# A change to a kernel

A Trainium2 kernel in Tile for eight cores. Each change is traced through the code before it is run; then its result is given, and at the end why.

## The inputs

From the reference program:

~~~python
D_MODEL = 1024
BATCH = 1
SEQ = 512
DEPTH = 1
MLA_HEADS = 8
MLA_Q_RANK = 384
MLA_KV_RANK = 256
MLA_NOPE = 64
MLA_ROPE = 32
MLA_V = 64
ROPE_BASE = 10000.0
DIFF_HEADS = 4
DIFF_D = 64
IN_SPLITS = (MLA_Q_RANK, MLA_KV_RANK, MLA_ROPE,
             2 * DIFF_HEADS * DIFF_D, 2 * DIFF_HEADS * DIFF_D, DIFF_HEADS * 2 * DIFF_D)
IN_WIDTH = sum(IN_SPLITS)
IN_OFFSETS = tuple(int(v) for v in np.cumsum(IN_SPLITS)[:-1])
REL_BUCKETS = 32
REL_MAX_DIST = 128
MEM_LEN = 256
MEM_HEADS = 4
MEM_HEAD_DIM = D_MODEL // MEM_HEADS
D_FF = 2816
Q_BLOCK = 128
ALPHA = (2.0 * DEPTH) ** 0.25
BETA = (8.0 * DEPTH) ** -0.25
LN_EPS = 1e-5
RMS_EPS = 1e-6
kernel_name = "hybrid_mla_diffattn_macaron_deepnorm"
~~~

The reference program's inputs, by name, type and shape, before any split over the cores:

~~~text
x: bfloat16 [1, 512, 1024]
mem: bfloat16 [1, 256, 1024]
rel_bias: bfloat16 [32, 8]
ffn1_w1: bfloat16 [1, 1024, 2816]
ffn1_w3: bfloat16 [1, 1024, 2816]
ffn1_w2: bfloat16 [1, 2816, 1024]
ln1_g: bfloat16 [1, 1024]
ln1_b: bfloat16 [1, 1024]
w_in: bfloat16 [1, 1024, 2208]
q_norm_g: bfloat16 [1, 384]
kv_norm_g: bfloat16 [1, 256]
w_q_b: bfloat16 [1, 384, 768]
w_kv_b: bfloat16 [1, 256, 1024]
lam_q1: bfloat16 [1, 64]
lam_k1: bfloat16 [1, 64]
lam_q2: bfloat16 [1, 64]
lam_k2: bfloat16 [1, 64]
diff_norm_g: bfloat16 [1, 128]
w_gate: bfloat16 [1, 1024, 2048]
b_gate: bfloat16 [1, 2048]
w_up_mla: bfloat16 [1, 512, 1024]
w_up_diff: bfloat16 [1, 512, 1024]
w_o: bfloat16 [1, 1024, 1024]
ln2_g: bfloat16 [1, 1024]
ln2_b: bfloat16 [1, 1024]
mem_w_q: bfloat16 [1, 1024, 1024]
mem_w_kv: bfloat16 [1, 1024, 2048]
mem_w_o: bfloat16 [1, 1024, 1024]
ln3_g: bfloat16 [1, 1024]
ln3_b: bfloat16 [1, 1024]
ffn2_w1: bfloat16 [1, 1024, 2816]
ffn2_w3: bfloat16 [1, 1024, 2816]
ffn2_w2: bfloat16 [1, 2816, 1024]
ln4_g: bfloat16 [1, 1024]
ln4_b: bfloat16 [1, 1024]
~~~

## The kernel

This version passes the check below. Parts that the changes do not touch are left out, as marked.

~~~python
import math
import numpy as np
import concourse.bass as bass
from concourse import mybir
from concourse.replica_groups import get_dma_mask_from_physical, logical_to_physical_core_id
BF = mybir.dt.bfloat16
F16 = mybir.dt.float16
F32 = mybir.dt.float32
ALU = mybir.AluOpType
ACTF = mybir.ActivationFunctionType
AX = mybir.AxisListType
GROUPS = [list(range(8))]
SHARD = ("core_a", "core_b", "hbm")
ALPHA = 2.0 ** 0.25
NEG = -1e30
def input_shard_spec():
    return {
        "rel_bias": (None, SHARD),
        "ffn1_w1": (None, None, SHARD),
        "ffn1_w3": (None, None, SHARD),
        "ffn1_w2": (None, SHARD, None),
        "ffn2_w1": (None, None, SHARD),
# ... lines 23 to 29 left out
def _bucket(n):
    n = np.maximum(n, 0)
    nf = np.maximum(n, 1).astype(np.float32)
    large = 16 + (np.log(nf / np.float32(16)) / np.float32(math.log(128 / 16)) * np.float32(16)).astype(np.int32)
    large = np.minimum(large, 31)
    return np.where(n < 16, n, large)
# ... lines 36 to 60 left out
def kernel(tc, ins, outs):
# ... lines 62 to 71 left out
    def gate(dmas, after):
        for d in dmas:
            tc.add_manual_dep(d.ins, after.ins.name,
                              mybir.DependencyInfo(mybir.DependencyClass.Sync, mybir.DependencyReason.DATA), reason="prefetch window")
    with (
        tc.sbuf_pool(name="sb", bufs=1) as sb,
        tc.psum_pool(name="ps", bufs=1) as ps,
        tc.tile_pool(name="dr", bufs=1, space=bass.MemoryType.DRAM) as dr,
        tc.manual_schedule(),
    ):
        def st(name, shape, dt, tag=None):
            return sb.tile(shape, dt, name=name, tag=tag or name)
        def pt(name, shape, bank, dt=F32):
            return ps.tile(shape, dt, name=name, tag=f"bank{bank}")
        def kk(j):
            return j // 2 + 4 * (j % 2)
# ... lines 88 to 92 left out
        def ffn_tiles(pfx):
            w13 = st(pfx + "_w13", [128, 8, 2, 352], BF, tag="w13")
            w2 = st(pfx + "_w2", [128, 3, 1024], BF, tag="w2")
            vs = [ins[f"{pfx}_w{i}"][0].rearrange("(k p) f -> p k f", p=128) for i in (1, 3)]
            return w13, w2, vs, ins[pfx + "_w2"][0]
# ... lines 98 to 135 left out
        gdr = dr.tile([1, 640], BF, name="gdr")
        hank = st("hank", [128, 512], BF)
        g0 = gdr[:]
        def bias_table():
            for i in range(2):
                gps = pt(f"gps{i}", [1, 320], 6 + i)
                pe.matmul(gps[:], lhsT=relb[:], rhs=ohb[:, i * 320:(i + 1) * 320], start=True, stop=True)
                dve.tensor_copy(gsb[:, i * 320:(i + 1) * 320], gps[:])
            sp.dma_start(out=gdr[:], in_=gsb[:])
            base_loads()
# ... lines 146 to 156 left out
        def base_loads():
            sp.dma_start(out=xown[0:64, :], in_=x_rows[:, 0:512])
            sp.dma_start(out=xown[64:128, :], in_=x_rows[:, 512:1024])
            for k0 in range(0, 8, 2):
                sp.dma_start(out=winc[:, k0:k0 + 2, :], in_=win_v[:, k0:k0 + 2, 0:672])
            sp.dma_start(out=hank[:], in_=bass.AP(tensor=g0.tensor, offset=g0.offset, ap=[[1, 128], [1, 512]]))
            sp.dma_start(out=rkt[64:128, :], in_=c_rk[bass.ds(pid * 64, 64), :])
            sp.dma_start(out=part[:], in_=c_par[bass.ds(pid, 1), :, :].rearrange("o p t -> (o p) t"))
            sp.dma_start(out=wqk[:, :, 0:64], in_=win_v[:, :, bass.ds(pid * 64 + 672, 64)])
            sp.dma_start(out=wqk[:, :, 64:128], in_=win_v[:, :, bass.ds(pid * 64 + 1184, 64)])
        paced = []
        def bulk(out_ap, in_ap, after=None, pace=True):
            d = sp.dma_start(out=out_ap, in_=in_ap)
            if pace and len(paced) >= 3:
                gate([d], paced[-3])
            if after is not None:
                gate([d], after)
            paced.append(d)
# ... lines 175 to 197 left out
        def x_chunk(k):
            tp = pt(f"xtp{k}", [128, 4, 128], 6 + k % 2, BF)
            for t in range(4):
                pe.transpose(tp[:, t, :], xs[:, t, k * 128:(k + 1) * 128], idb[:])
            src = tp[:].rearrange("p t c -> p (t c)")
            if k % 2 == 0:
                dve.tensor_copy(xT[:, k, :], src)
            else:
                act.copy(xT[:, k, :], src)
        LANDED = ((0, 0, 256), (1, 0, 128), (1, 128, 256))
        HB = ((4, 1), (0, 4), (5, 3))
        PIECES = ((0, 256), (256, 128), (384, 128))
        def receivers(nm):
            return [st(f"{nm}rcv{q}", [128, 8, w], BF, tag=f"rcv{q}") for q, (_, w) in enumerate(PIECES)]
        MS = ((0, 128), (128, 128), (256, 96))
        def tails(name, tag):
            t = st(name, [128, 8 * 192 + 256], BF, tag=tag)
            return t[:, 0:1536].rearrange("p (k c) -> p k c", k=8), t[:, 1536:1792]
        def pack(eng, tail, w13, k0):
            k = slice(k0, k0 + 2)
            for o, n, d in ((256, 64, 0), (320, 32, 128)):
                eng.tensor_copy(tail[:, k, d:d + 2 * n].rearrange("p k (i c) -> p k i c", i=2), w13[:, k, :, o:o + n])
        def ffn(rhs, w13, w2, nm, cc, sems, rcv, tail, tail_silu, before=None):
            hp = [[pt(f"{nm}h{m}{i}", [128, 256 if (m, i) == (2, 1) else 512], 2 * m + i) for i in range(2)] for m in range(3)]
            for ks in (range(0, 4), range(4, 8)):
                order = [(k, m) for k in ks for m in range(3)] if ks[0] == 0 else [(k, m) for m in (2, 0, 1) for k in ks]
                for k, m in order:
                    if before is not None:
                        before(k, m)
                    o, n = MS[m]
                    j = k if nm == "f1" else (4, 0, 1, 2, 3, 5, 6, 7)[k]
                    w = k if nm == "f1" else kk(j)
                    if m == 2:
                        pe.matmul(hp[2][0][:], lhsT=tail[:, w, 0:128], rhs=rhs(j), start=k == 0, stop=k == 7)
                        for kt in range(8) if k == 7 else ():
                            jt = kt if nm == "f1" else (4, 0, 1, 2, 3, 5, 6, 7)[kt]
                            for h in range(2):
                                half_rhs = rhs(jt)[:, h * 256:h * 256 + 256] if nm == "f1" else rhs(jt)[:, 4 * h:4 * h + 4, :]
                                pe.matmul(hp[2][1][h * 64:(h + 1) * 64, :], lhsT=tail[:, kt if nm == "f1" else kk(jt), 128:192], rhs=half_rhs,
                                          start=kt == 0, stop=kt == 7)
                        continue
# ... lines 239 to 256 left out
            for q, (c0, w) in enumerate(PIECES):
                snd = st(f"{nm}snd{q}", [128, 8, w], BF, tag=f"snd{q}")
                per = min(512 // w, 4)
                for g in range(0, 8 // per, 2):
                    ops = [pt(f"{nm}o{q}{g + e}", [128, per, w], (6, 7, 0, 1)[g + e] if q == 0 else ((2, 3), (6, 7))[q - 1][e]) for e in range(2)]
                    for ms in ((0, 2), (1,)):
                        for e, op in enumerate(ops):
                            for s in range(per):
                                t0 = (per * (g + e) + s) * 64
                                for m in ms:
                                    n = MS[m][1]
                                    for h in range(2):
                                        pe.matmul(op[h * 64:(h + 1) * 64, s, :], lhsT=aT[0:n, m, t0:t0 + 64],
                                                  rhs=w2[0:n, m, h * 512 + c0:h * 512 + c0 + w],
                                                  start=m == 0 and s == 0, stop=m == 1, skip_group_check=True)
                    for e, op in enumerate(ops):
                        dst = snd[:, per * (g + e):per * (g + e + 1), :]
                        if e == 0:
                            act.activation(dst, op[:], ACTF.Copy, scale=0.5)
                        else:
                            evac = dve.tensor_scalar(out=dst, in0=op[:], scalar1=0.5, scalar2=None, op0=ALU.mult)
                inc = cc.remote_dma_broadcast_einops(rcv[q][:], snd[:], remote_sem=sems[q], rearrange="R p S f -> S p R f")
# ... lines 279 to 287 left out
        def keep_warm(n):
            if n:
                wps = pt(f"wps{warm_count[0]}", [128, 512], 0)
                warm_count[0] += 1
                for _ in range(n):
                    pe.matmul(wps[:], lhsT=idb[:], rhs=warm[:], start=True, stop=True)
# ... lines 294 to 313 left out
            def finish():
                dve.reciprocal(out=rstd[:], in_=std[:])
            return mean, rstd, finish
        def table(func):
            wsil = st(f"tab{len(tabs)}", [128, 1], F32, tag="tab")
            tabs.append(0)
            act.activation(wsil[:], ones1[:], func)
# ... lines 321 to 323 left out
        def ln_T(ys, nm, gi, bi, fill=None, **kw):
# ... lines 325 to 342 left out
            for j in (4, 7, 5, 6):
                k = kk(j)
                src, g, o = tps[(1, 1, 2, 3)[j - 4]][:, (j == 5) * 64:(j == 5) * 64 + 64], gT[:, gi + k:gi + k + 1], gT[:, bi + k:bi + k + 1]
                if j == 7:
                    dve.tensor_scalar(out=hT[:, j, :], in0=src, scalar1=g, scalar2=o, op0=ALU.mult, op1=ALU.add)
                else:
                    op = act.activation(hT[:, j, :], src, ACTF.Identity, bias=o, scale=g)
            hT_ops.append(op)
# ... lines 351 to 354 left out
        def residual(yt, hT, start=True):
            for q in range(2):
                for b in (2 * q, 2 * q + 1):
                    for a in range(2):
                        for h in range(2):
                            pe.matmul(yt[q][h * 64:(h + 1) * 64, (b % 2) * 128:(b % 2) * 128 + 128],
                                      lhsT=hT[:, 2 * b + h, :], rhs=alh[:, a, :],
                                      start=start and b % 2 == 0 and a == 0, stop=False, skip_group_check=True)
        def reduce8(yt, rcv, pieces=range(len(PIECES)), start=False):
            for q in pieces:
                c0, w = PIECES[q]
                for r in range(8):
                    pe.matmul(yt[c0 // 256][:, c0 % 256:c0 % 256 + w], lhsT=idb[:], rhs=rcv[q][:, r, :], start=start and r == 0 and c0 % 256 == 0, stop=r == 7, skip_group_check=True)
        gT = st("gT", [128, 56], F32)
        bgh = st("bgh", [128, 2], F32)
# ... lines 370 to 372 left out
        def side():
            gtp = pt("gtp", [128, 56], 4, BF)
            pe.transpose(gtp[:], gvec[:], idb[0:56, 0:56])
            dve.tensor_copy(gT[:], gtp[:])
            dve.tensor_scalar(out=dgs[:], in0=gT[:, grow["diff_norm_g"]:grow["diff_norm_g"] + 1], scalar1=0.4, scalar2=None, op0=ALU.mult)
            dve.tensor_scalar(out=bgh[:], in0=gT[:, 54:56], scalar1=0.5, scalar2=None, op0=ALU.mult)
            dve.tensor_tensor(out=lt[:, 0, :], in0=lamv[:, 0, :], in1=lamv[:, 1, :], op=ALU.mult)
            dve.tensor_tensor(out=lt[:, 1, :], in0=lamv[:, 2, :], in1=lamv[:, 3, :], op=ALU.mult)
            dve.tensor_reduce(out=ls[:], in_=lt[:], op=ALU.add, axis=AX.X)
        def x_ahead(k, m):
            if (k, m) == (4, 0):
                bias_table()
            if k == 8:
                side()
                return
            if m == (0 if k < 4 else 2):
                for c in ((0, 1) if k == 0 else (k + 1, k + 2) if k in (1, 3, 5) else ()):
                    x_chunk(c)
            if (k, m) in ((0, 0), (2, 0), (3, 1), (4, 2)):
                pack(dve, w13ta, w13a, {0: 0, 2: 2, 3: 4, 4: 6}[k])
# ... lines 393 to 398 left out
        def hAj(j):
            return hA[j // 4][:, :, j % 4, :]
        def send_h(cc, dst, hT, sems):
            for i, (j0, d) in enumerate(dst):
                n = d.shape[2]
                inc = cc.remote_dma_broadcast_einops(d.rearrange("p r j t -> p r (j t)"),
                                                     hT[:, j0:j0 + n, :].rearrange("p j t -> p (j t)"),
                                                     remote_sem=sems[i], repeat="R p f -> S p R f")
                cc.wait_inc(sems[i], inc, acquire=[d])
# ... lines 408 to 418 left out
            def mem_turn(bank, t, k0, n):
                tp = pt(f"mtp{bank}", [128, n, 128], bank, BF)
                for k in range(n):
                    pe.transpose(tp[:, k, :], mems[:, t, (k0 + k) * 128:(k0 + k + 1) * 128], idb[:])
                return mT[:, k0:k0 + n, t * 128:(t + 1) * 128], tp[:]
# ... lines 424 to 440 left out
            def mem_evac():
                act.copy(*late[0])
                dve.tensor_copy(*late[1])
            def mem_rest():
                mem_ps.append(mem_values())
            def mem_values():
                mvp = pt("mvp", [128, 2, 128], 1)
                for t in range(2):
                    for k in range(8):
                        pe.matmul(mvp[:, t, :], lhsT=mT[:, k, t * 128:(t + 1) * 128], rhs=wmv[:, k, :], start=k == 0, stop=k == 7)
                return mvp
            mkp_ = []
            def mem_keys(ks):
                if not mkp_:
                    mkp_.append(pt("mkp", [128, 256], 0))
                mkp = mkp_[0]
                for k in ks:
                    pe.matmul(mkp[:], lhsT=wmk[:, k, :], rhs=mT[:, k, :], start=k == 0, stop=k == 7)
            mem_ps = []
            h1T = ln_T(y1, "l1", grow["ln1_g"], grow["ln1_b"], (mem_evac, mem_rest), cols=LANDED)
            mem_keys(range(8))
            act.copy(mkv[:, 256:512], mem_ps[0][:].rearrange("p a b -> p (a b)"))
            act.copy(mkv[:, 0:256], mkp_[0][:])
            send_h(cc, ((0, hA[0]), (4, hA[1])), h1T, cc.sems[3:5])
            for k in (1, 2):
                bulk(wu[:, k, :], wu_v[0][:, k, :], hT_ops[-1], False)
            cpa = pt("cpa", [128, 384], 2)
            cpb = pt("cpb", [128, 384], 3)
            for j in range(8):
                pe.matmul(cpa[0:64, 0:384], lhsT=h1T[:, j, :], rhs=winc[:, kk(j), 0:384], start=j == 0, stop=j == 7)
                pe.matmul(cpb[64:128, 0:288], lhsT=h1T[:, j, :], rhs=winc[:, kk(j), 384:672], start=j == 0, stop=j == 7)
            wq = st("wq", [128, 3, 128], F16)
            wk = st("wk", [128, 2, 128], F16)
            for b in range(3):
                g = gT[:, grow["q_norm_g"] + b:grow["q_norm_g"] + b + 1]
                dve.tensor_scalar(out=wq[:, b, 0:96], in0=wqb[:, b, :], scalar1=g, scalar2=None, op0=ALU.mult)
                dve.tensor_scalar(out=wq[:, b, 96:112], in0=wqb[:, b, 80:96], scalar1=g, scalar2=None, op0=ALU.mult)
                dve.tensor_scalar(out=wq[:, b, 112:128], in0=wqb[:, b, 64:80], scalar1=g, scalar2=None, op0=ALU.mult)
            for b in range(2):
                g = gT[:, grow["kv_norm_g"] + b:grow["kv_norm_g"] + b + 1]
                dve.tensor_scalar(out=wk[:, b, :], in0=wkvb[:, b, :], scalar1=g, scalar2=None, op0=ALU.mult)
            wkm = st("wkm", [128, 2, 128], F16)
            for b in range(2):
                for i in range(2):
                    dve.tensor_scalar(out=wkm[:, b, i * 64:i * 64 + 64], in0=wk[:, b, 64:128], scalar1=part[:, i:i + 1], scalar2=None, op0=ALU.mult)
            scr = st("scr", [128, 384], BF)
            ss = st("ss", [128, 1], F32)
            act.activation(scr[64:128, 0:256], cpb[64:128, 0:256], ACTF.Square, scale=256 ** -0.5, accum_out=ss[64:128, :])
            act.activation(scr[0:64, :], cpa[0:64, :], ACTF.Square, scale=384 ** -0.5, accum_out=ss[0:64, :])
            cstd = st("cstd", [128, 1], F32)
            act.activation(cstd[:], ss[:], ACTF.Sqrt, bias=epsv[:, 2:3], scale=1.0)
            cn = st("cn", [128, 384], F16)
            dve.memset(cn[64:128, 256:320], 0.0)
            kr1 = st("kr1", [128, 32], F32)
            kr2 = st("kr2", [128, 32], F32)
            dve.tensor_tensor(out=kr1[64:128, :], in0=cpb[64:128, 256:288], in1=rkt[64:128, 0:32], op=ALU.mult)
            dve.tensor_tensor(out=kr2[64:128, 0:16], in0=cpb[64:128, 272:288], in1=rkt[64:128, 32:48], op=ALU.mult)
            dve.tensor_tensor(out=kr2[64:128, 16:32], in0=cpb[64:128, 256:272], in1=rkt[64:128, 48:64], op=ALU.mult)
            for i in range(2):
                pool_e.tensor_tensor(out=cn[64:128, 320 + 32 * i:352 + 32 * i], in0=kr1[64:128, :], in1=kr2[64:128, :], op=ALU.add)
            rc = st("rc", [128, 1], F32)
            dve.reciprocal(out=rc[:], in_=cstd[:])
            dve.tensor_scalar(out=cn[0:64, 0:384], in0=cpa[0:64, 0:384], scalar1=rc[0:64, :], scalar2=None, op0=ALU.mult)
            act.activation(cn[64:128, 0:256], cpb[64:128, 0:256], ACTF.Copy, scale=rc[64:128, :])
            act.activation(le[:], ls[:], ACTF.Exp)
            keep_warm(2)
            qps = pt("qps", [128, 512], 6)
            kps = pt("kps", [128, 512], 7)
            def diff_qk(js):
                for j in js:
                    pe.matmul(qps[0:64, :], lhsT=wqk[:, kk(j), 0:64], rhs=hAj(j), start=j == 0, stop=j == 7)
                    pe.matmul(kps[64:128, :], lhsT=wqk[:, kk(j), 64:128], rhs=hAj(j), start=j == 0, stop=j == 7)
            diff_qk(range(0, 5))
            ctp = pt("ctp", [128, 3, 128], 1, F16)
            for b in range(3):
                pe.transpose(ctp[:, b, :], cn[:, b * 128:(b + 1) * 128], idh[:])
            cT = st("cT", [128, 384], F16)
            c_sent = dve.tensor_copy(cT[:], ctp[:].rearrange("p a b -> p (a b)"))
            inc = cc.remote_dma_broadcast_einops(cA[:].rearrange("p r j t -> p r (j t)"), cT[:],
                                                 remote_sem=cc.sems[5], repeat="R p f -> S p R f")
            cc.wait_inc(cc.sems[5], inc, acquire=[cA[:]])
            inc = cc.remote_dma_broadcast_einops(kvA[:], mkv[:], remote_sem=cc.sems[6], repeat="R p f -> S p R f")
            cc.wait_inc(cc.sems[6], inc, acquire=[kvA[:]])
        nlam = st("nlam", [128, 1], F32)
        dve.scalar_tensor_tensor(out=nlam[:], in0=le[:, 1:2], scalar=-0.2, in1=le[:, 0:1], op0=ALU.add, op1=ALU.subtract)
        g4 = st("g4", [128, 2, 512], BF)
        for k in range(3, 8):
            bulk(wu[:, k, :], wu_v[k // 4][:, k % 4, :], c_sent)
        wo = st("wo", [128, 8, 1024], BF, tag="wg0")
        for k in range(5):
            bulk(wo[:, k, :], sq_v["w_o"][:, k, :])
        wmq = st("wmq", [128, 8, 1024], BF, tag="wg1")
        w13b, w2b, vs, v2 = ffn_tiles("ffn2")
        g_sent_ = []
        def load_ffn2():
            for k0 in range(0, 8, 2):
                for i in range(2):
                    bulk(w13b[:, k0:k0 + 2, i, :], vs[i][:, k0:k0 + 2, :], g_sent_[0], False)
        S_BANKS = (4, 5, 0)
        class Unit:
            def __init__(self, n_, nm, i, qT, kT, vv, extra, dst, obank):
                self.idx, self.nm, self.i, self.qT, self.kT, self.vv, self.extra, self.dst, self.obank = n_, nm + str(i), i, qT, kT, vv, extra, dst, obank
                self.n = (i + 1) * 128
            def scores(self):
                i, n = self.i, self.n
                self.s = pt(self.nm + "s", [128, 512], S_BANKS[self.idx % 3])
                pe.matmul(self.s[:, 0:n], lhsT=self.qT[:, i * 128:(i + 1) * 128], rhs=self.kT[:, 0:n], start=True, stop=False, skip_group_check=True)
                self.extra(self.s, i, n)
            def peak(self):
                n = self.n
                self.m = st(self.nm + "nm", [128, 1], F32, tag=f"nm{self.idx % 3}")
                dve.tensor_reduce(out=self.m[:], in_=self.s[:, 0:n], op=ALU.max, axis=AX.X, negate=True)
            def soft(self):
                n = self.n
                self.p = st(self.nm + "p", [128, 512], F16, tag=f"p{self.idx % 3}")
                self.l = st(self.nm + "l", [128, 1], F32, tag=f"l{self.idx % 3}")
                act.activation(self.p[:, 0:n], self.s[:, 0:n], ACTF.Exp, bias=self.m[:], scale=1.0, accum_out=self.l[:])
            def invert(self):
                self.rl = st(self.nm + "rl", [128, 1], F32, tag=f"rl{self.idx % 2}")
                dve.reciprocal(out=self.rl[:], in_=self.l[:])
            def rescale(self):
                self.invert()
                self.spread()
            def spread(self):
                self.dg = st(self.nm + "dg", [128, 128], F16, tag=f"dg{self.idx % 2}")
                dve.tensor_scalar(out=self.dg[:], in0=idh[:], scalar1=self.rl[:], scalar2=None, op0=ALU.mult)
            def turn(self):
                self.tp = pt(self.nm + "tp", [128, 512], 6 + self.idx % 2)
                for b in range(self.i + 1):
                    pe.matmul(self.tp[:, b * 128:(b + 1) * 128], lhsT=self.p[:, b * 128:(b + 1) * 128], rhs=self.dg[:], start=True, stop=True)
            def flip(self):
                self.pT = st(self.nm + "pT", [128, 512], F16, tag=f"pT{self.idx % 2}")
                if self.i == 2 and self.idx >= 4:
                    act.copy(self.pT[:, 0:self.n], self.tp[:, 0:self.n])
                else:
                    dve.tensor_copy(self.pT[:, 0:self.n], self.tp[:, 0:self.n])
            def out(self):
                i = self.i
                op = pt(self.nm + "o", [128, 128], self.obank)
                for b in range(i + 1):
                    pe.matmul(op[:], lhsT=self.vv[:, b, :], rhs=self.pT[:, b * 128:(b + 1) * 128], start=b == 0, stop=b == i)
                o_ops.append(act.copy(self.dst[:, 2 * i:2 * i + 2, :].rearrange("p s t -> p (s t)"), op[:]))
        o_ops = []
        diff_qk(range(5, 8))
        act.copy(dk[0:64, :], kps[64:128, :])
        for c in (slice(384, 512), slice(0, 384)):
            dve.tensor_scalar(out=dq[0:64, c], in0=qps[0:64, c], scalar1=0.125, scalar2=None, op0=ALU.mult)
        vps = pt("vps", [128, 4, 128], 1)
        def values(ts):
            for t in ts:
                for j in range(8):
                    for h in range(2):
                        pe.matmul(vps[h * 64:(h + 1) * 64, t, :], lhsT=hA[j // 4][:, 2 * t + h, j % 4, :], rhs=wvd[:, kk(j), :], start=j == 0, stop=j == 7)
        values((0, 1))
        vD = st("vD", [128, 4, 128], F16)
        oD = st("oD", [128, 8, 64], F16)
        rD = st("rD", [128, 8, 64], F16)
        oM = st("oM", [128, 8, 64], F16)
        rM = st("rM", [128, 8, 64], F16)
        mq = st("mq", [128, 512], F16)
        mk = st("mk", [128, 512], F16)
        vM = st("vM", [128, 4, 128], F16)
        def diff_bias(sp_, i, n):
            pe.matmul(sp_[:, 0:n], lhsT=jb, rhs=hank[:, 512 - n:512], start=False, stop=True, skip_group_check=True)
        def causal(sp_, i, n):
            pe.matmul(sp_[:, i * 128:n], lhsT=idb[:], rhs=mkb, start=False, stop=True, skip_group_check=True)
        def mla_qk():
            pool_e.tensor_copy(mk[64:128, :].rearrange("p (r t) -> p r t", r=8), cA[64:128, :, 5, :])
            U[0].rescale()
            U[0].turn()
            qp = [pt(f"qp{i}", [128, 512], (2, 7)[i]) for i in range(2)]
            for b in range(3):
                for i in range(2):
                    r = slice(64 * i, 64 * i + 64)
                    pe.matmul(qp[i][r, :], lhsT=wq[:, b, r], rhs=cA[:, :, 2 * b, :], start=b == 0, stop=b == 2)
            kp = pt("kp", [128, 512], 3)
            for b in range(2):
                pe.matmul(kp[:], lhsT=wk[:, b, :], rhs=cA[:, :, 2 * b + 1, :], start=b == 0, stop=b == 1)
            return qp, kp
        def mla_v():
            vmp = pt("vmp", [128, 4, 128], 1)
            for t in range(4):
                for b in range(2):
                    for h in range(2):
                        pe.matmul(vmp[h * 64:(h + 1) * 64, t, :], lhsT=cA[:, 2 * t + h, 2 * b + 1, :], rhs=wkm[:, b, :], start=b == 0, stop=b == 1)
            return vmp
        units = [Unit(e, "d", i, dq, dk, vD, diff_bias, oD, 3) for e, i in enumerate((3, 2, 1, 0))]
        units += [Unit(4 + e, "m", i, mq, mk, vM, causal, oM, (1, 2, 1, 2)[e]) for e, i in enumerate((3, 2, 1, 0))]
        od = st("od", [128, 4, 64], F32)
        hBt = st("hB", [128, 4096], F16, tag="winc")
        hB = {}
        for j0, n in HB:
            hB[j0] = hBt[:, j0 * 512:(j0 + n) * 512].rearrange("p (r j t) -> p r j t", r=8, j=n)
        def hBj(j):
            j0 = 0 if j < 4 else 4 if j == 4 else 5
            return hB[j0][:, :, j - j0, :]
        rcv2 = receivers("f2")
        rG = st("rG", [128, 2, 8, 64], F16)
        with tc.collective(replica_groups=GROUPS, shared_outs=[rD[:], rM[:], hBt[:], oA[:], rG[:]] + [r[:] for r in rcv2], sems=13) as cc:
            U = units
            N = len(U)
            for e in range(3):
                U[e].scores()
                if e < 2:
                    U[e].peak()
                    U[e].soft()
            values((2, 3))
            sG = st("sG", [128, 2, 8, 64], F16)
            gps_ = {}
            g_ops = []
            todo = [(g, j) for g in range(2) for j in range(8)]
            def gate_part(n):
                for _ in range(n):
                    g, j = todo.pop(0)
                    if j == 0:
                        gps_[g] = pt(f"gate{g}", [128, 512], 2 + g)
                    pe.matmul(gps_[g][:], lhsT=wgs[:, kk(j), g * 128:(g + 1) * 128], rhs=hAj(j), start=j == 0, stop=j == 7)
                    if j == 7:
                        g_ops.append(act.activation(sG[:, g], gps_[g][:].rearrange("p (r t) -> p r t", r=8), ACTF.Tanh, bias=bgh[:, g:g + 1], scale=0.5))
                    if j == 7 and g == 1:
                        send_gate(1)
            def send_gate(g):
                g_sem = cc.sems[(11, 9)[g]]
                inc = cc.remote_dma_broadcast_einops(rG[:, g], sG[:, g], remote_sem=g_sem, rearrange="R p S f -> S p R f")
                cc.wait_inc(g_sem, inc, acquire=[rG[:, g]])
            qp, kp = mla_qk()
            act.copy(vD[:], vps[:])
            for t in range(N + 1):
                if 0 < t < N - 1:
                    U[t].turn()
                if t + 2 < N:
                    U[t + 2].peak()
                    U[t + 2].soft()
                if t + 1 < N:
                    U[t + 1].invert()
                    if t == N - 2:
                        U[t].flip()
                    U[t + 1].spread()
                if t < N and t != N - 2:
                    U[t].flip()
                if t == 0:
                    dve.tensor_tensor(out=mq[64:128, :], in0=qp[1][64:128, :], in1=rqt[64:128, :], op=ALU.mult)
                    act.activation(mq[0:64, :], qp[0][0:64, :], ACTF.Copy, scale=96 ** -0.5)
                    act.copy(mk[0:64, :], kp[0:64, :])
                if t == 2:
                    act.copy(vM[:], vmp[:])
                if t == N:
                    dve.scalar_tensor_tensor(out=od[:], in0=rD[:, 1::2, :], scalar=nlam[:], in1=rD[:, 0::2, :], op0=ALU.mult, op1=ALU.add)
                if t in (6, 8):
                    gate_part(1)
                if t >= 1:
                    U[t - 1].out()
                if t == N - 2:
                    U[N - 1].turn()
                if t + 3 < N:
                    U[t + 3].scores()
                if t == 1:
                    vmp = mla_v()
                if 1 <= t <= 5:
                    gate_part(2)
                if t >= 1:
                    if t - 1 in (3, 7):
                        r, o, i = (rD, oD, 0) if t - 1 == 3 else (rM, oM, 1)
                        inc = cc.remote_dma_broadcast_einops(r[:], o[:], remote_sem=cc.sems[i], rearrange="R p S f -> S p R f")
                        cc.wait_inc(cc.sems[i], inc, acquire=[r[:]])
                        if i == 0:
                            send_gate(0)
            osq = st("osq", [128, 256], BF)
            act.activation(osq[:], od[:].rearrange("p a b -> p (a b)"), ACTF.Square)
            gate_part(3)
            oss = pt("oss", [128, 2], 0)
            for a in range(2):
                pe.matmul(oss[:, a:a + 1], lhsT=osq[:, a * 128:(a + 1) * 128], rhs=onesd[:, 0:1], start=True, stop=True)
            ors = st("ors", [128, 2], F32)
            ove = st("ove", [128, 2], F32)
            dve.tensor_scalar(out=ove[:], in0=oss[:], scalar1=1e-6, scalar2=None, op0=ALU.add)
            pool_e.tensor_tensor(out=ors[:], in0=ove[:], in1=half[:].broadcast_to([128, 2]), op=ALU.pow)
            gate_part(1)
            g_sent = g_ops[-1]
            g_sent_.append(g_sent)
            for k in (5, 6, 7):
                bulk(wo[:, k, :], sq_v["w_o"][:, k, :], o_ops[-1] if k < 7 else g_sent, False)
            wmo = st("wmo", [128, 8, 1024], BF, tag="wB")
            for w, nm in ((wmq, "mem_w_q"), (wmo, "mem_w_o")):
                for k in range(0, 8, 2):
                    bulk(w[:, k:k + 2, :], sq_v[nm][:, k:k + 2, :], g_sent, False)
            load_ffn2()
            y2 = [pt(f"y2{q}", [128, 256], 4 + q)[:] for q in range(2)]
            residual(y2, h1T)
            omp = st("omp", [128, 4, 64], F16)
            odg = st("odg", [128, 2, 128], F16)
            orb = [pt(f"orb{a}", [128, 128], 2 + a) for a in range(2)]
            odn = st("odn", [128, 4, 64], F16)
            dve.tensor_tensor(out=omp[:], in0=rM[:, 0::2, :], in1=rM[:, 1::2, :], op=ALU.add)
            def diff_norm():
                for a in range(2):
                    dve.tensor_scalar(out=odg[:, a, :], in0=idh[:], scalar1=ors[:, a:a + 1], scalar2=None, op0=ALU.mult)
                    pe.matmul(orb[a][:], lhsT=onesh[:], rhs=odg[:, a, :], start=True, stop=True)
                for a in range(2):
                    dve.scalar_tensor_tensor(out=odn[:, 2 * a:2 * a + 2, :].rearrange("p a b -> p (a b)"), in0=od[:, 2 * a:2 * a + 2, :].rearrange("p a b -> p (a b)"),
                                             scalar=dgs[:], in1=orb[a][:], op0=ALU.mult, op1=ALU.mult)
            def project(yt, zT, w, pairs):
                for j, q in pairs:
                    for h in range(2):
                        pe.matmul(yt[q][h * 64:(h + 1) * 64, :], lhsT=zT[:, j, :],
                                  rhs=w[:, j, h * 512 + q * 256:h * 512 + q * 256 + 256],
                                  start=False, stop=j == 7, skip_group_check=True)
            def up(i, src, q):
                yp = pt(f"up{i}{q}", [128, 4, 64], (6, 1, 7, 0)[2 * i + q])
                for b in range(4):
                    for m in range(q, 8, 2):
                        pe.matmul(yp[:, m // 2, :], lhsT=wu[:, 4 * i + b, m * 128:(m + 1) * 128], rhs=src[:, b, :],
                                  start=b == 0 and m == q, stop=b == 3, skip_group_check=True)
                return yp
            def gated(i, yps, z, q):
                dve.scalar_tensor_tensor(out=z[:, q::2, :], in0=rG[:, q, 4 * i:4 * i + 4, :],
                                         scalar=1.0, in1=yps[:], op0=ALU.add, op1=ALU.mult)
            z0, z = [st(nm, [128, 8, 64], F16) for nm in ("z0", "z1")]
            u0 = [up(0, omp, 0)]
            diff_norm()
            u0.append(up(0, omp, 1))
            u1 = [up(1, odn, q) for q in range(2)]
            for q in range(2):
                gated(0, u0[q], z0, q)
                gated(1, u1[q], z, q)
                s_ = slice(q, 8, 2)
                dve.tensor_tensor(out=z[:, s_, :], in0=z0[:, s_, :], in1=z[:, s_, :], op=ALU.add)
            project(y2, z, wo, [(j, q) for j in (0, 2, 4, 6) for q in range(2)] + [(j, q) for q in range(2) for j in (1, 3, 5, 7)])
            table(ACTF.Sqrt)
            h2T = ln_T(y2, "l2", grow["ln2_g"], grow["ln2_b"])
            table(ACTF.Exp)
            mqT = st("mqT", [128, 8, 64], F16)
            mqp = [pt(f"mqp{g}", [128, 4, 64], 2 + g) for g in range(2)]
            y3 = [pt(f"y3{q}", [128, 256], 4 + q)[:] for q in range(2)]
            mnm = st("mnm", [128, 2], F32)
            mp = st("mp", [128, 2, 256], F16)
            ml = st("ml", [128, 2], F32)
            mrl = st("mrl", [128, 2], F32)
            mpT = st("mpT", [128, 2, 2, 128], F16)
            moT = st("moT", [128, 8, 64], F16)
            dg = [st(f"mdg{a}", [128, 128], F16) for a in range(2)]
            rb = st("mrb", [128, 2, 128], F32, tag="hm")
            for g in range(2):
                for js in (range(0, 4), range(4, 8)):
                    for m in range(4 * g, 4 * g + 4):
                        for j in js:
                            pe.matmul(mqp[g][:, m % 4, :], lhsT=wmq[:, kk(j), m * 128:(m + 1) * 128], rhs=h2T[:, j, :],
                                      start=j == 0 and m % 4 == 0, stop=j == 7, skip_group_check=True)
                dve.tensor_scalar(out=mqT[:, 4 * g:4 * g + 4, :], in0=mqp[g][:], scalar1=1.0 / 16, scalar2=None, op0=ALU.mult)
            for a in range(2):
                msp = pt(f"msp{a}", [128, 256], (1, 0)[a])
                for c in range(2):
                    for h in range(2):
                        m = 2 * (2 * a + h) + c
                        pe.matmul(msp[h * 64:(h + 1) * 64, :], lhsT=mqT[:, m, :], rhs=kvA[:, m, 0:256], start=c == 0, stop=c == 1)
                dve.tensor_reduce(out=mnm[:, a:a + 1], in_=msp[:], op=ALU.max, axis=AX.X, negate=True)
                act.activation(mp[:, a, :], msp[:], ACTF.Exp, bias=mnm[:, a:a + 1], scale=1.0, accum_out=ml[:, a:a + 1])
            for a in range(2):
                mtp = pt(f"mtp_{a}", [128, 2, 128], 2 + a)
                for c in range(2):
                    pe.matmul(mtp[:, c, :], lhsT=mp[:, a, c * 128:(c + 1) * 128], rhs=idh[:], start=True, stop=True)
                act.copy(mpT[:, a, :, :], mtp[:])
                dve.reciprocal(out=mrl[:, a:a + 1], in_=ml[:, a:a + 1])
                dve.tensor_scalar(out=dg[a][:], in0=idh[:], scalar1=mrl[:, a:a + 1], scalar2=None, op0=ALU.mult)
                if a == 0:
                    residual(y3, h2T)
                mrp = pt(f"mrp{a}", [128, 128], (1, 0)[a])
                pe.matmul(mrp[:], lhsT=onesh[:], rhs=dg[a][:], start=True, stop=True)
                act.copy(rb[:, a, :], mrp[:])
            for a in range(2):
                mop = pt(f"mop{a}", [128, 4, 64], 6 + a)
                for m in range(4 * a, 4 * a + 4):
                    hd = m // 2
                    for c in range(2):
                        pe.matmul(mop[:, m % 4, :], lhsT=kvA[:, m, 256 + c * 128:256 + (c + 1) * 128],
                                  rhs=mpT[:, a, c, (hd % 2) * 64:(hd % 2) * 64 + 64], start=c == 0, stop=c == 1)
                dve.tensor_tensor(out=moT[:, 4 * a:4 * a + 4, :].rearrange("p (h c) t -> p h c t", c=2), in0=mop[:].rearrange("p (h c) t -> p h c t", c=2),
                                  in1=rb[:, a, :].rearrange("p (h o t) -> p h o t", h=2, o=1).broadcast_to([128, 2, 2, 64]), op=ALU.mult)
            project(y3, moT, wmo, [(j, q) for j in range(4) for q in range(2)] + [(j, q) for q in range(2) for j in range(4, 8)])
            table(ACTF.Sqrt)
            h3T = ln_T(y3, "l3", grow["ln3_g"], grow["ln3_b"])
            bulk(w2b[:, 0:2, :], v2[0:256, :].rearrange("(k p) d -> p k d", p=128), hT_ops[-1], False)
            bulk(w2b[0:96, 2, :], v2[256:352, :], hT_ops[-1], False)
            for i, nm in enumerate(("ln4_g", "ln4_b")):
                for h in range(2):
                    bulk(g4[h * 64:(h + 1) * 64, i, :], ins[nm][0:1, h * 512:(h + 1) * 512].broadcast_to([64, 512]), hT_ops[-1], False)
            table(ACTF.Silu)
            w13t, tl2 = tails("w13t", "wA")
            for k0 in (0, 2, 4):
                pack(pool_e, w13t, w13b, k0)
            send_h(cc, [(j0, hB[j0]) for j0, _ in HB], h3T, cc.sems[2:4] + cc.sems[10:11])
            pack(pool_e, w13t, w13b, 6)
            keep_warm(2)
            ffn(hBj, w13b, w2b, "f2", cc, cc.sems[4:7], rcv2, tail=w13t, tail_silu=tl2)
            table(ACTF.Sqrt)
            y4 = [pt("y40", [128, 256], 4)[:], pt("y41", [128, 128], 5)[:], pt("y42", [128, 128], 1)[:]]
            xo = st("xo", [128, 512], F32)
            xo3 = st("xo3", [128, 512], BF)
            def gather4(q, start):
                for r in range(8):
                    pe.matmul(y4[q], lhsT=idb[:], rhs=rcv2[q][:, r, :], start=start and r == 0, stop=r == 7, skip_group_check=True)
            gather4(0, True)
            gather4(1, True)
            for b in range(4):
                for a in range(2):
                    for h in range(2):
                        d = y4[max(b - 1, 0)][h * 64:(h + 1) * 64, (128 if b == 1 else 0):(256 if b == 1 else 128)]
                        pe.matmul(d, lhsT=h3T[:, 2 * b + h, :], rhs=alh[:, a, :], start=b == 3 and a == 0, stop=False, skip_group_check=True)
            gather4(2, False)
            mean, rstd, finish = norm(y4, "l4", cols=((0, 0, 256), (1, 0, 128), (2, 0, 128)))
            o_parts = []
            for i, (o, n) in enumerate(((0, 256), (256, 128), (384, 128))):
                s = slice(o, o + n)
                dve.scalar_tensor_tensor(out=xo[:, s], in0=y4[i], scalar=mean[:], in1=g4[:, 0, s], op0=ALU.subtract, op1=ALU.mult)
                if i == 0:
                    finish()
                dve.scalar_tensor_tensor(out=xo3[:, s], in0=xo[:, s], scalar=rstd[:], in1=g4[:, 1, s], op0=ALU.mult, op1=ALU.add)
                if i != 1:
                    o_parts.append((oA[:, i // 2], xo3[:, 128 * i:128 * i + 256], cc.sems[(7, 12, 8)[i]]))
            for arm in tc.SwitchCoreId([mybir.EngineType.Pool]):
                me = arm.logical % 8
                cores = [logical_to_physical_core_id(arm.logical - me + r, arm.node_id_4, trn_type="TRN2") for r in range(8)]
                masks = [get_dma_mask_from_physical(c, cores[0]) for c in cores]
                for dst, src, sem in o_parts if me else ():
                    cc.remote_dma(dst[:, me, :], src, remote_sem=sem, pid=cores[0] % 8, routing_id=arm.pa.rid, dma_engine_mask=masks[me])
                if me == 0:
                    for dst, src, sem in o_parts:
                        cc.wait_inc(sem, sum(bin(k).count("1") for k in masks[1:]), acquire=[dst])
        ov = out[0].rearrange("(r t) (h q c) -> h q t r c", r=8, h=2, q=2)
        for q, h, eng in ((0, 0, sp), (0, 1, sp), (1, 0, sp), (1, 1, act)):
            o = h * 512 + q * 256
            eng.dma_start(out=out[0, 0:64, o:o + 256], in_=xo3[h * 64:h * 64 + 64, q * 256:q * 256 + 256])
        for q in range(2):
            for h, eng in enumerate((sp, act)):
                eng.dma_start(out=ov[h, q][:, 1:8, :], in_=oA[h * 64:h * 64 + 64, q, 1:8, :])
~~~

## The check

Each version is built for the chip and then run in the instruction-level simulator with its race detector on. The run must end, and the outputs must be finite and agree with the reference within bounds. A version can fail by a data race, a semaphore race, a deadlock, NaN or inf, wrong values, a read of memory that it has not written, or a refusal by the build. The simulator fills memory that was never written with NaN and refuses most reads of bytes that still belong to an earlier tile. Tile gives a tile its slot at its first write; tiles of one tag take their slots in the order in which the code first writes them, while other ready work may be reordered; a deadlock over slots is found when the kernel is built.

## Change 1, to the kernel above

~~~diff
--- before.py
+++ after.py
@@ -687,7 +687,7 @@
                 if t == N:
                     dve.scalar_tensor_tensor(out=od[:], in0=rD[:, 1::2, :], scalar=nlam[:], in1=rD[:, 0::2, :], op0=ALU.mult, op1=ALU.add)
                 if t in (6, 8):
-                    gate_part(1)
+                    gate_part(2 if t == 6 else 1)
                 if t >= 1:
                     U[t - 1].out()
                 if t == N - 2:
@@ -697,7 +697,7 @@
                 if t == 1:
                     vmp = mla_v()
                 if 1 <= t <= 5:
-                    gate_part(2)
+                    gate_part(1 if t == 1 else 2)
                 if t >= 1:
                     if t - 1 in (3, 7):
                         r, o, i = (rD, oD, 0) if t - 1 == 3 else (rM, oM, 1)
~~~

### Trace

1. Hunk 1: in the `t in (6, 8)` branch, `gate_part` takes 2 at t=6 instead of 1; t=8 keeps 1. Hunk 2: in the `1 <= t <= 5` branch, t=1 takes 1 instead of 2. Touched: the list `todo` (16 entries), PSUM tiles `gate0` (bank 2) and `gate1` (bank 3), halves `sG[:, 0]` and `sG[:, 1]`, `g_ops`, and the position of the sends on `cc.sems[11]` and `cc.sems[9]`. No shape or tag changes.

2. Does `todo` run empty or keep leftovers? Before: t=1..5 give 10, t=6 gives 11, t=8 gives 12, then `gate_part(3)` gives 15 and `gate_part(1)` 16. After: t=1 gives 1, t=2 gives 3, t=3 gives 5, t=4 gives 7, t=5 gives 9, t=6 gives 11, t=8 gives 12, then 15 and 16. No `pop(0)` meets an empty list, and `g_ops[-1]` is still the g=1 Tanh. The total closes.

3. Does bank 2 collide? `gate0` is created at entry 0, now at t=1 as before, after `qp0`, which is read at t=0 by `act.activation(mq[0:64, :], qp[0][0:64, :], ...)`. Its last entry, index 7 (g=0, j=7), moves from t=4 to t=5. The next tile on bank 2 is the output of `U[5]`, created by `U[t - 1].out()` at t=6. Entry 7 and its Tanh at t=5 are earlier in the code, so the tag order holds.

4. Does bank 3 collide? `gate1` starts at entry 8. Before, the t=5 entries were 8 and 9; now they are 7 and 8, so it still starts at t=5. The `d` units use `obank` 3, the last being `U[3].out()` at t=4, before it. `gate1` finishes at the final `gate_part(1)`, and `orb1` on bank 3 comes later. This is unchanged.

5. Who writes `sG[:, 0]`? Only `g_ops.append(act.activation(sG[:, g], gps_[g][:]..., ACTF.Tanh, ...))` under `if j == 7`. For g=0 that is entry 7, the eighth popped. By the counts of step 2, seven entries are popped through t=4 and the eighth at t=5.

6. Who reads `sG[:, 0]`? `send_gate(0)`, through `cc.remote_dma_broadcast_einops(rG[:, g], sG[:, g], remote_sem=g_sem, ...)` with `g_sem = cc.sems[11]`. The call sits under `if t - 1 in (3, 7)` and `if i == 0`, hence at t=4, tied to the `rD` send and not to the gate's progress. Within trip t=4 the order is: `U[3].out()`, `U[7].scores()`, `gate_part(2)`, then the sends.
   Before the change that `gate_part(2)` popped entries 6 and 7, so the Tanh preceded the send. Now it pops entries 5 and 6, and the Tanh has not been issued.

7. Could another line have written those bytes under `sG`? It is made by `sG = st("sG", [128, 2, 8, 64], F16)` with its own tag and no memset. `sG[:, 1]` is written only at entry 15. So at t=4 no byte of `sG` has been written at all, and the tile's first write is the Tanh in trip t=5.

8. Can dependency tracking move the Tanh ahead of the send? The send comes first in the code, so it finds no earlier writer to wait for; the later Tanh becomes a write after that read. No manual edge ties the send to the Tanh; `gate` is called only for bulk loads. The send therefore reads unwritten `sG[:, 0]` on every schedule.

9. What would follow if the read were let through? NaN, or whatever the slot held, lands in `rG[:, 0]` on every core, and `gated(i, yps, z, 0)` uses it in `rG[:, q, 4 * i:4 * i + 4, :]`, so `z` and then `y2` are spoiled. That comes after the read itself.

10. Is the other send sound? `send_gate(1)` is called inside `gate_part` directly after the g=1 Tanh at entry 15, so its source is written before it.

11. Weighing: counts, banks and the g=1 path close. The g=0 send in trip t=4 precedes the only writer of its source, now in trip t=5, with certainty. The forecast is a failure at the read of never-written `sG[:, 0]`; NaN in later values, or a stop at the build over a tile with no slot yet, are less likely first reports.

Verdict before the run: it reads memory that it has not written, or goes out of bounds (chance of passing: 3 in 100).

### Result

The version read memory that it had not written, or went out of bounds.

~~~text
concourse.bass_interp.WorkerFailure: Worker process crashed during simulation: 2 (exit code 1), 4 (exit code 1), 6 (exit code 1), 7 (exit code 1), 8 (exit code 1)
Worker 2 raised RuntimeError: Attempt to read data for sbuf tensor sG_886 (id: 111) accessed memory that's uninitialized
(The other workers' errors are in this exception's `raised`, and on stderr.)
~~~

## Trying a fix

Steps 6 to 8 found this fault. Worker 2's `sG_886` is the tile `sG`, which `send_gate(0)` reads in trip t=4 before its Tanh in t=5. The shorter `gate_part` at t=1 caused it. The repair ties the g=0 send to its Tanh, as g=1 already is.

~~~diff
--- before.py
+++ after.py
@@ -658,6 +658,6 @@
                     if j == 7:
                         g_ops.append(act.activation(sG[:, g], gps_[g][:].rearrange("p (r t) -> p r t", r=8), ACTF.Tanh, bias=bgh[:, g:g + 1], scale=0.5))
-                    if j == 7 and g == 1:
-                        send_gate(1)
+                    if j == 7:
+                        send_gate(g)
             def send_gate(g):
                 g_sem = cc.sems[(11, 9)[g]]
@@ -704,6 +704,4 @@
                         inc = cc.remote_dma_broadcast_einops(r[:], o[:], remote_sem=cc.sems[i], rearrange="R p S f -> S p R f")
                         cc.wait_inc(cc.sems[i], inc, acquire=[r[:]])
-                        if i == 0:
-                            send_gate(0)
             osq = st("osq", [128, 256], BF)
             act.activation(osq[:], od[:].rearrange("p a b -> p (a b)"), ACTF.Square)
~~~

Each half of `sG` is now sent once, directly after its Tanh: g=0 in trip t=5, g=1 at the last `gate_part(1)`. The order of sends stays rD, gate 0, rM, gate 1 on every core, with the same slots and counts, and `rG` is read only later. The remaining risk is an ordering between cores that rested on the g=0 send standing in t=4; no printed line shows one. Chance of passing: 92 in 100.

The patched version passed the check.

The run confirms that sending each half of `sG` directly after its Tanh clears the read and exposes no second fault; the patched version was not run on a chip. It cures the fault and adds no wait beyond the one on the producer. Both paced counts of the change stay. The g=0 push now stands in trip t=5 instead of t=4; t=5 is the trip into which the change moved the Tanh that writes its data. The two hunks were tested only together.

## Why change 1 failed

The rule that decides the case is that data must be written before it is sent; it comes from the code and the message. Before the change, the count of 2 at t=1 protected the send: trips 1 to 4 popped eight entries. A chip would be harmed: by the code the push carries old SBUF contents into `rG[:, 0]`, which `gated` multiplies into `z`. On a chip this was not run.

The trace in hindsight. The forecast was right. Steps 5 to 8 decided it, and they hold. Recounted as well: step 2's total of 16 (9, 11, 12, 15, 16), step 3's move of entry 7 from t=4 to t=5, and step 4's entries 7 and 8 at t=5 against 8 and 9 before. The failing run agrees with step 8: nothing put the Tanh ahead of the send. It also settles step 11's doubt about a build stop, since the program was built and workers crashed in simulation. Step 9's spread of bad values was not run. Step 1 lists the position of the sends among what the change touches, but the change moves neither send: `send_gate(0)` stays in trip t=4 and `send_gate(1)` stays after the last entry; only the g=0 Tanh moves past its send. Step 8's remark that `gate` is called only for bulk loads goes beyond the printed lines, since left-out lines could call it too; the printed calls agree with it. The patched version passed, which bears out steps 2 to 4 and 10: the counts, the banks and the g=1 path are sound.

To carry over. When a change moves work between trips of a loop, recount the trip in which each producer's last piece is issued, and compare it with any send or other read placed at a fixed trip rather than after that producer.
